# A change to a kernel

A Trainium2 kernel in raw Bass. Each change is traced through the code before it is run; then its result is given, and at the end why.

## The inputs

From the reference program:

~~~python
D_MODEL = 1024
BATCH = 1
SEQ = 512
DEPTH = 2
N_MIXERS = 3
ROPE_THETA = 500000.0
NORM_EPS = 1e-6
BLOCK = 128
NEG_INF = -1e30
SWA_HEADS = 16
SWA_KV_HEADS = 4
SWA_HEAD_DIM = D_MODEL // SWA_HEADS
SWA_GROUP = SWA_HEADS // SWA_KV_HEADS
SWA_WINDOW = 128
SWA_ROT = SWA_HEAD_DIM // 4
RWKV_HEAD_DIM = 64
RWKV_HEADS = D_MODEL // RWKV_HEAD_DIM
RWKV_DECAY_LORA = 64
RWKV_A_LORA = 64
RWKV_GATE_LORA = 160
RWKV_GN_EPS = 64e-5
MLA_HEADS = 16
MLA_NOPE = 64
MLA_ROPE = 32
MLA_V = 64
MLA_Q_LORA = 384
MLA_KV_LORA = 256
FFN_DIM = 2816
CONV_WIDTH = 3
F32 = jnp.float32
DEPTH_2 = 1
N_MEM = 256
A_HEADS = 4
A_HEAD_DIM = 64
A_V_DIM = 2 * A_HEAD_DIM
B_GROUPS = ((128, 1), (512, 4), (2048, 16))
B_HEADS_PER_GROUP = 4
B_HEAD_DIM = 128
C_HEADS = 4
C_HEAD_DIM = 128
N_BRANCHES = 3
BRANCH_WIDTH = 512
D_FF = -(-8 * D_MODEL // (3 * 256)) * 256
Q_BLOCK = 128
EPS = 1e-6
ALIBI_MAX_BIAS = 8.0
A_QK_COLS = A_HEADS * 2 * A_HEAD_DIM
A_V_COLS = A_HEADS * A_V_DIM
D_IN = sum(IN_SIZES)
def setup_inputs(seed=0):
    out = dict(first_inputs(seed))
    for name, value in second_inputs(seed + 1).items():
        if name != "x":
            out[name + "_2"] = value
    return out
def setup_inputs(seed=0):
    import zlib
    import numpy as np
    out = dict(_drawn_inputs(seed))
    spreads = {}
    factors = {'swa_q_gain': 6.419,
     'swa_k_gain': 5.587,
     'swa_sinks': 8.0,
     'rwkv_w1': 4.434,
     'rwkv_w2': 4.402,
     'rwkv_lnx_b': 7.229,
     'norm_mix_2': 4.928,
     'b_gate_2': 8.0,
     'a_q_norm_2': 8.0,
     'a_k_norm_2': 8.0,
     'a_lambda_q2_2': 44.368,
     'a_lambda_k2_2': 200.0,
     'a_subln_2': 29.43,
     'b_q_norm_2': 8.0,
     'b_k_norm_2': 8.0,
     'mem_norm_2': 8.0,
     'c_q_norm_2': 8.0,
     'c_k_norm_2': 8.0,
     'norm_ffn_2': 5.373}
    for name, (base, spread) in spreads.items():
        noise = np.random.default_rng([zlib.crc32(name.encode()), seed]).standard_normal(out[name].shape)
        drawn = base * np.exp(spread * noise) if base else spread * noise
        out[name] = __import__('jax').numpy.asarray(drawn.astype(out[name].dtype))
    for name, factor in factors.items():
        out[name] = (out[name] * factor).astype(out[name].dtype)
    return out
~~~

## The kernel

This version passes the check below. Parts that the changes do not touch are left out, as marked.

~~~python
import math
from contextlib import ExitStack
import numpy as np
import concourse.bass as bass
from concourse import mybir
F32 = mybir.dt.float32
F32R = mybir.dt.float32r
ALU = mybir.AluOpType
ACT = mybir.ActivationFunctionType
AX = mybir.AxisListType
P = 128
T = 512
D = 1024
KT = D // P
TT = T // P
FFN = 2816
FT = FFN // P
# ... lines 18 to 21 left out
SPLITS = 3
LIN_BANKS = 2
C = 64
NC = T // C
KAPPA = math.exp(-0.5)
NEG = -1e30
# ... lines 28 to 57 left out
def constants():
# ... lines 59 to 68 left out
    for h in range(2):
        for i in range(8):
            lo, hi = 64 * h + i, 64 * h + 8 + i
            perm[hi, lo], perm[lo, hi] = -1.0, 1.0
            cos[lo] = cos[hi] = np.cos(ang[i])
            sin[lo] = sin[hi] = np.sin(ang[i])
    c["perm"], c["cos"], c["sin"] = perm, cos, sin
    q, k = p[:, None], p[None, :]
    c["band"] = np.concatenate([np.where(k >= q, 0, NEG), np.zeros((P, P)), np.where(k <= q, 0, NEG)], 1)
    half_, i, t = p[:, None] // 64, p[:, None] % 64, np.arange(64)[None, :]
    before, upto = [], []
    for q in range(2):
        d0 = half_ == q
        before.append(np.where(d0, i < t, i > t))
        upto.append(np.where(d0, i <= t, i >= t))
    after = [np.where(half_ == q, i > t, i < t) for q in range(2)]
    b16, b32 = i // 16 == t // 16, i // 32 == t // 32
    c["lane_mask"] = np.concatenate([m for q in range(2) for m in (upto[q], before[q], upto[q])], 1) * 1.0
    c["diag"] = np.concatenate([before[q] & b16 for q in range(2)], 1) * 1.0
    c["diag_t"] = np.concatenate([after[q] & b16 for q in range(2)], 1) * 1.0
    c["merge"] = np.concatenate([after[q] & m for m in (b32 & ~b16, ~b32) for q in range(2)], 1) * 1.0
    c["eye64"] = (i == t) * 1.0
    r = np.ones((P, T))
    r[:, ::64] = 0
# ... lines 93 to 106 stand in the diff
class Steps:
    def __init__(self, sem, names):
        self.sem, self.names, self.n = sem, list(names), 0
        self.index = {n: i for i, n in enumerate(self.names)}
# ... lines 111 to 116 left out
def program(nc, x_in, mem_in, w_in, vec_in, row_in, const_in, small_in, x_spill, out):
    with ExitStack() as ctx:
        build(nc, ctx, x_in, mem_in, w_in, vec_in, row_in, const_in, small_in, x_spill, out)
def build(nc, ctx, x_in, mem_in, w_in, vec_in, row_in, const_in, small_in, x_spill, out):
# ... lines 121 to 134 left out
    def at(off, *dims):
        n = int(np.prod(dims))
        assert off + n <= TOTAL, off + n
        v = arena[:, off:off + n]
        if len(dims) == 1:
            return v
        if len(dims) == 2:
            return v.rearrange("p (a b) -> p a b", a=dims[0])
        return v.rearrange("p (a b c) -> p a b c", a=dims[0], b=dims[1])
# ... lines 144 to 180 left out
    psum = [banks[:, 512 * i:512 * i + 512] for i in range(8)]
# ... lines 182 to 185 left out
    mxc, denc = tiny[:, 40:52], tiny[:, 52:64]
# ... lines 187 to 216 left out
    copied = sem("copied")
# ... lines 218 to 220 left out
    def bank_of(t):
        return psum[bank_index(t)]
    def wait_bank(pe, t):
        before = [u for u in range(max(0, t - 2 * LIN_BANKS), t) if bank_index(u) == bank_index(t)]
# ... lines 225 to 237 left out
    def split_low(pool, w):
# ... lines 239 to 242 left out
        hi, lo = wsplit[w % SPLITS]
        pool.tensor_tensor(lo[:, 0:n], ring[w % RING][:, 0:n], hi[:, 0:n].bitcast(F32), ALU.subtract).then_inc(w_low, 1)
    units = {}
    def unit_list():
        out_ = []
        def add(ph, **k):
            k["u"] = len(out_)
            out_.append(k)
            units.setdefault(ph, []).append(k)
# ... lines 252 to 261 stand in the diff
                add("c", G=G, first=True, last=True, h=h, qb=qb, lo=0, n=MT, g=0, c=0)
                G += 1
# ... lines 264 to 270 stand in the diff
    M.nsq = at(NORM, 2, 512)
    M.nacc, M.nrs = at(NORM + 1024, 512), at(NORM + 1536, 512)
    o = BASE + 2 * KT * T
    M.score = at(o, NBUF, 512); o += NBUF * 512
    M.q = at(o, KT, T); o += KT * T
# ... lines 276 to 282 left out
    M.rs = at(o, 2, 512); o += 1024
# ... lines 284 to 294 left out
    F.rs = at(o, 512); o += 512
    assert o <= NORM, o
    F.acc = at(NORM, 4, 512)
    B = Mem()
    o = BASE + 2 * KT * T
    B.score = at(o, NBUF, 512)
    B.oT = pair(o, 4, T); o += NBUF * 512
    B.sq = at(o, 2, 512); o += 1024
    B.stmp = at(o, 2, 512); o += 1024
    B.mix = at(o, KT, T); o += KT * T
    B.gs = at(o, 2, 512); o += 1024
    B.tmp = at(o, 512); o += 512
    B.O4 = at(o, TT, 512); o += TT * 512
    B.aq = at(o, 4, T)
    B.ak = at(o + 2048, 4, T)
    B.av = at(o + 4096, TT, 512)
    B.biasA = at(o + 6144, 4, 896)
    B.tA = at(o + 9728, 128)
    B.dist = at(o + 9856, 896)
    assert o + 9856 + 896 <= NORM, o
# ... lines 315 to 321 stand in the diff
    B.mem = at(o + 4096, KT, N_MEM)
    B.memn = pair(o + 6144, KT, N_MEM)
    B.mixed = pair(o, KT, T)
    B.pts = at(NORM, 2, 512)
    B.rs = at(NORM + 1024, 2, 512)
# ... lines 327 to 330 left out
    for name, n in [("swa_q", 8), ("swa_k", 4), ("a_q", 4), ("a_k", 4), ("a_o", 4)] + \
            [(f"b_{w}{h}", 3) for h in range(4) for w in "qk"] + [("c_k", 4), ("c_q", 4)]:
        hn[name] = nh
        nh += n
    HN_SQ, HN_ST, HN_RS, HN_Q, HN_PERM, HN_OUT = (sem(n) for n in (
        "hn_squared", "hn_summed", "hn_rsqrt", "hn_scaled", "rope_permuted", "rope_done"))
    for name, h0 in hn.items():
        for i, t in enumerate(tiles_of.get(name, [])):
            release[t] = (HN_Q, h0 + i + 1)
# ... lines 340 to 367 left out
    for L in range(3):
        for n, t in enumerate(tiles_of[f"up{L}"]):
            release[t] = (up_scaled, 44 * L + n + 1)
    gate_done, mix_done = sem("gate_done"), sem("mix_done")
    for b in range(3):
        for n, t in enumerate(tiles_of[f"mix{b}"]):
# ... lines 374 to 377 left out
    NGAIN = {"tok0": ("norm_tok", 0), "tok1": ("norm_tok", 8), "ch0": ("norm_ch", 0), "ch1": ("norm_ch", 8),
# ... lines 379 to 383 left out
    kp_full = sem("kp_full")
    TURN0 = {"a_o": 0, "b_o": 4, "c_o": 8}
    OUT_BANK = {"a_o": 5, "b_o": 2, "c_o": 2}
    x_saved, x_back = sem("x_saved"), sem("x_back")
# ... lines 388 to 393 stand in the diff
    SW_S, SW_M, SW_N, SW_P, SW_R, SW_L, SW_PT, SW_C, SW_O = (sem(n) for n in (
        "swa_scores", "swa_max", "swa_neg_max", "swa_probs", "swa_norm", "swa_scaled", "swa_turned", "swa_copied", "swa_out"))
    DA_S, DA_M, DA_N, DA_P, DA_R, DA_L, DA_PT, DA_C, DA_V, DA_D = (sem(n) for n in (
        "diff_scores", "diff_max", "diff_neg_max", "diff_probs", "diff_factor", "diff_joined", "diff_turned", "diff_copied",
# ... lines 398 to 400 left out
    PAIRS = [(i, qb, max(0, qb - 1), min(TT - 1, qb + 1) - max(0, qb - 1) + 1) for i in range(8) for qb in range(TT)]
    DIFFS = [(h, qb) for h in range(4) for qb in range(TT)]
    two_of = lambda v, s: v[:, 2 * s:2 * s + 2]
    bias_ready = sem("bias_ready")
# ... lines 405 to 418 left out
    def act_split(act, name, i, src, dst):
        s0, source, v0 = SG[name]
        if source is not None:
            act.wait_ge(source, v0 + i + 1)
        act.activation(dst[0], src((s0 + i) % 2), ACT.Copy).then_inc(act_high, 1)
    def dve_split(dve, name, i, src, dst):
        s0 = SG[name][0]
        dve.wait_ge(act_high, s0 + i + 1)
        dve.tensor_tensor(dst[1], src((s0 + i) % 2), dst[0].bitcast(F32), ALU.subtract).then_inc(act_low, 1)
# ... lines 428 to 434 left out
        def link(ins):
            n[0] += 1
            ins.then_inc(s, 1)
            eng.wait_ge(s, n[0])
# ... lines 439 to 472 left out
    R.U = [at(o + 256 * i, 2, 2, C) for i in range(2)]; o += 512
# ... lines 474 to 477 left out
    R.X = at(o, 2, C); o += P
# ... lines 479 to 495 left out
    G = [tmp[11], rn]
# ... lines 497 to 499 left out
    N_KP = 1
# ... lines 501 to 522 left out
    PI, PJ, PX, PP = psum[0:2], psum[2:4], psum[4:6], psum[6:8]
# ... lines 524 to 532 left out
    def pe_rwkv(pe, tile, two_tiles, turn_values):
# ... lines 534 to 537 left out
        def lora(j, n, bank):
            d = int(n[2])
            src, i = (R.w1h, 0) if n[:2] == "sw" else (R.a1h, 1)
# ... lines 541 to 551 left out
        def turn_y(j, n, bank):
            od.wait(pe, j, "bp" if n == "bt" else "yn")
            for t in range(TT):
                src = R.bp[:, t * P:(t + 1) * P] if n == "bt" else R.Y[j % 2][0][:, t, :, :].rearrange("p a b -> p (a b)")
                mm = pe.transpose(bank[:, t * P:(t + 1) * P], src, ident)
            op.inc(mm, n)
        def aux(i, q):
            j, slot = i // TT, 2 * (i % TT) + q
            bank = PP[1]
# ... lines 561 to 619 left out
        def square(i, h, s):
# ... lines 621 to 623 left out
            else:
                a2.wait(pe, i, f"S{s - 1}_{h}")
                src = R.P2 if s == 2 else R.P4
# ... lines 627 to 633 left out
        def grow(i, h, s):
            u = lambda r, q: R.U[i % 2][r, h, q, :]
            if s == 2:
                d2.wait(pe, i, f"M_{h}")
                g2.wait(pe, i, f"U1_{h}")
                lhs = half_of(R.P2, h, 1)
            elif s == 3:
                d2.wait(pe, i, f"U2_{h}")
                lhs = half_of(R.P4, h, 1)
            elif s == 4:
                d2.wait(pe, i, f"U3_{h}")
                lhs = lambda r, q: R.D[r, h, q, :]
            else:
                a2.wait(pe, i, f"Q{s - 4}_{h}")
                lhs, u = half_of(R.P2, h, 1), half_of(R.P2, h, 0)
            p2.inc(product(PI[h], 0, lhs, u), f"U{s}_{h}")
        def merge(i, h, m):
# ... lines 651 to 653 left out
            d2.wait(pe, i, f"U{m + 3}_{h}")
# ... lines 655 to 678 left out
        def solve(it, q):
            c, st = it % TT, 2 * it + q
            d2.wait(pe, it, "U6_1")
            dc.wait(pe, st, "X")
# ... lines 683 to 691 left out
        def advance_state(it, q):
            c, st = it % TT, 2 * it + q
            ac.wait(pe, st, "SA")
            last = c == TT - 1 and q == 1
# ... lines 696 to 736 left out
        pe.wait_ge(kp_full, 16 * N_KP)
# ... lines 738 to 787 left out
    def act_rwkv(act, link, copy_tiles):
# ... lines 789 to 820 left out
        def sigmoid(j, n, bank):
            d = int(n[2])
            dst, bias = (sw, "w0") if n[:2] == "sw" else (sa, "a0")
# ... lines 824 to 829 left out
        def factor(j, n):
# ... lines 831 to 836 left out
            rd.wait(act, j, f"G{d}")
# ... lines 838 to 896 left out
        for i in range(ITERS + 1):
# ... lines 898 to 906 left out
            def outputs(q):
                it = i - 1
                pc.wait(act, 2 * it + q, "Y")
                for p in range(2):
                    d, ch, n = lane(it % TT, q, p)
                    o_ = act.activation(R.Y[it // TT % 2][d][hf(p), ch, :, :], both_x[hf(p), :, C:2 * C], ACT.Copy)
# ... lines 913 to 978 left out
    def pool_rwkv(pool, advance, advance_tiles, load_back):
# ... lines 980 to 1011 left out
        pool.dma_start(kp_rw, const_in[:, sum(CONST_SIZE[:2]):sum(CONST_SIZE[:3])]).then_inc(kp_full, 16)
# ... lines 1013 to 1022 left out
        pool.wait_ge(kp_full, 16 * N_KP)
# ... lines 1024 to 1055 left out
    def dve_rwkv(dve, link, move_values):
# ... lines 1057 to 1068 left out
        for i, (name, mu) in enumerate(VARIANTS):
            for kt in range(KT):
                n_ = KT * i + kt
                to = R.stmp[:, (SG["xv"][0] + n_) % 2, :]
                if i == 0:
                    normed(kt)
                    dve.wait_ge(kept_ready, kt + 1)
                    dve.scalar_tensor_tensor(to, s[:, kt, :], hmv[:, kt:kt + 1], to, ALU.mult, ALU.add).then_inc(xv_ready, 1)
                else:
# ... lines 1078 to 1080 left out
                    dve.scalar_tensor_tensor(to, s[:, kt, :], vcol("mu", 8 * mu + kt), h[:, kt, :],
                                             ALU.mult, ALU.add).then_inc(xv_ready, 1)
# ... lines 1083 to 1170 left out
        dve.wait_ge(kp_full, 16 * N_KP)
# ... lines 1172 to 1240 left out
        for i in range(ITERS + 1):
# ... lines 1242 to 1244 left out
            def add_u(s):
                for h in range(2):
                    p2.wait(dve, i, f"U{s}_{h}")
# ... lines 1248 to 1252 left out
                dc.inc(dve.tensor_tensor(R.X, both_x[:, :, 0:C], R.TK[it % 2][:, :, 2 * P + C * q:2 * P + C * q + C], ALU.add), "X")
# ... lines 1254 to 1335 left out
    def _(pe):
        def tile(t, rhs, gate=None, mid=None):
            wait_bank(pe, t)
            for p, (b0, n) in zip(pieces_of[t], cut(kts_of[t])):
                pe.wait_ge(w_low, p + 1)
                hi, lo = wsplit[p % SPLITS]
                for b in range(n):
# ... lines 1343 to 1346 left out
                    dst = bank_of(t)[:, 0:x[0].shape[-1]]
# ... lines 1348 to 1358 left out
        def two_tiles(t, rhs, gate):
# ... lines 1360 to 1363 left out
            for kt in range(KT):
# ... lines 1365 to 1367 left out
                for u, p in halves:
                    hi, lo = wsplit[p % SPLITS]
# ... lines 1370 to 1381 left out
        def rope_turn(H):
            pe.wait_ge(HN_Q, H + 1)
# ... lines 1384 to 1389 left out
        def turn_values(name, f, src):
            v0, c0 = VT[name]
            v = v0 + f
            pe.wait_ge(copied, c0 + f + 1)
            if v >= 2:
                pe.wait_ge(v_moved, v - 1)
            if f < 2 and name in ("b_v1", "b_v2", "b_v3"):
                pe.wait_ge(AT_D, units["b" + str(int(name[-1]) - 1)][-1]["G"] + 1)
# ... lines 1398 to 1400 left out
        def project(names, rhs, gate=None, first=None):
            seq = [(name, f, t, N_MEM if name in ("c_k", "c_v") else T) for name in names
                   for f, t in enumerate(tiles_of[name])]
            def small(i):
                if i == 0 and first:
                    first()
                if 1 <= i <= len(seq):
                    name, f, _, width = seq[i - 1]
# ... lines 1409 to 1415 left out
            for i, (name, f, t, _) in enumerate(seq):
# ... lines 1417 to 1419 left out
        def norm(name, width=T):
            n = NORMS.index(name)
            pe.wait_ge(N_ACC, (KT - 1) * (n + 1))
            pe.matmul(psum[7][:, 0:width], ones, M.nacc[:, 0:width], start=True, stop=False)
            pe.wait_ge(N_SQ, KT * n)
            pe.matmul(psum[7][:, 0:width], ones, M.nsq[:, (KT - 1) % 2, 0:width], start=False, stop=True).then_inc(N_ST, 1)
        def attend(ph):
            us = units[ph]
            L = LAG[ph]
            A = att(ph)
            def scores(U):
                u, q, h, c, g = U["u"], U["qb"], U["h"], U["c"], U["g"]
                if u >= 3:
                    pe.wait_ge(AT_P if ph == "c" else AT_M, u - 2)
                ks = slice(U["lo"] * P, (U["lo"] + U["n"]) * P)
# ... lines 1435 to 1442 stand in the diff
                pe.wait_ge(AT_P, u + 1)
                if u >= 2:
                    pe.wait_ge(AT_C, u - 1)
                for b in range(U["n"]):
                    mm = pe.transpose(psum[5 + u % 2][:, b * P:(b + 1) * P], A.score[:, u % NBUF, b * P:(b + 1) * P], ident)
                mm.then_inc(AT_PT, 1)
            def pv(U):
                u, h = U["u"], U["h"]
                pe.wait_ge(AT_C, u + 1)
                if U["first"] and U["G"] >= 1:
                    pe.wait_ge(AT_D, U["G"])
                for b in range(U["n"]):
# ... lines 1455 to 1462 stand in the diff
            last = {"c": "c_q"}.get(ph, f"b_k{ph[-1]}")
            pe.wait_ge(HN_Q, hn[last] + len(tiles_of[last]))
            for s in range(len(us) + L + 1):
                if s < len(us):
# ... lines 1467 to 1469 left out
                if s == L + 1:
                    v = {"c": "c_v"}.get(ph, f"b_v{ph[-1]}")
# ... lines 1472 to 1477 left out
        def attend_swa():
            pe.wait_ge(HN_OUT, hn["swa_k"] + 4)
            lin_banks_left("swa_v")
            for s in range(len(PAIRS) + 4):
                if s < len(PAIRS):
                    i, qb, lo, n = PAIRS[s]
# ... lines 1484 to 1490 left out
                if 0 <= r < len(PAIRS):
                    i, qb, lo, n = PAIRS[r]
# ... lines 1493 to 1503 left out
                if 0 <= r < len(PAIRS):
                    i, qb, lo, n = PAIRS[r]
# ... lines 1506 to 1514 left out
        def attend_diff():
            pe.wait_ge(HN_Q, hn["a_k"] + 4)
            lin_banks_left("a_v")
            for s in range(len(DIFFS) + 4):
                if s < len(DIFFS):
                    h, qb = DIFFS[s]
# ... lines 1521 to 1538 left out
                if 0 <= r < len(DIFFS):
                    h, qb = DIFFS[r]
# ... lines 1541 to 1547 left out
        def turn_out(name, src, n, after=None):
            for f in range(n):
                if f >= 2:
                    if name == "a_o":
                        pe.wait_ge(HN_Q, hn[name] + f - 1)
# ... lines 1553 to 1571 left out
        project(["swa_q", "swa_k", "swa_v"], lambda name: h_split, gate=lambda kt: wait_split(pe, "tok0", kt), first=first_norm)
# ... lines 1573 to 1613 left out
    def _(act):
        link = linker(act, act_chain)
        def advance(t):
            for p in pieces_of[t]:
                split_high(act, p + SPLITS)
        def hn_tiles(name, n, group, width=T, src=None):
            h0 = hn[name]
            s = att(name)
            for i in range(n):
                H = h0 + i
                if src is None:
                    t = tiles_of[name][i]
                    if s is M:
                        act.wait_ge(swa_normed, H + 1)
                        bank = M.u[:, H % 2, :]
                    else:
                        wait_tile(act, t)
                        bank = bank_of(t)
                else:
                    bank = src(i)
                if H >= 2:
                    act.wait_ge(HN_ST, H - 1)
                act.activation(s.sq[:, H % 2, 0:width], bank[:, 0:width], ACT.Square).then_inc(HN_SQ, 1)
                if src is None:
                    advance(t)
                act.wait_ge(HN_ST, H + 1)
                if H >= 2:
                    act.wait_ge(HN_Q, H - 1)
                r = s.rs[:, H % 2, 0:width]
                link(act.activation(r, psum[2 + H % 2][:, 0:width], ACT.Ln, bias=EPS, scale=1.0 / group))
                act.activation(r, r, ACT.Exp, bias=ZB, scale=-0.5).then_inc(HN_RS, 1)
        def copy_tiles(name, dst, func=ACT.Copy, only=None, buffers=2):
            for k, t in enumerate(tiles_of[name]):
                if only is not None and k != only:
                    continue
                wait_tile(act, t)
                if name in VT:
                    v = VT[name][0] + k
# ... lines 1652 to 1658 stand in the diff
            if name != "mem":
                act.wait_ge(x_ready, NXB[name] + j + 1)
            if j >= 2:
                act.wait_ge(N_ACC, (KT - 1) * n + j - 1)
# ... lines 1663 to 1666 left out
            act.activation(M.nsq[:, j % 2, 0:width], src[:, j, :], ACT.Square).then_inc(N_SQ, 1)
        def norm(name, width=T, dst=None, tmp=None, to=M.nrs):
            n = NORMS.index(name)
            act.wait_ge(N_ST, n + 1)
            r = to[:, 0:width]
            link(act.activation(r, psum[7][:, 0:width], ACT.Ln, bias=EPS, scale=1.0 / D))
            act.activation(r, r, ACT.Exp, bias=ZB, scale=-0.5).then_inc(N_RS, 1)
            if dst is not None:
                for j in range(KT):
                    act_split(act, name, j, lambda p: tmp[:, p, 0:width], dst[j])
        def x_high(name, j):
            g, o_ = NGAIN[name]
            act.activation(HS[j][0], xT[:, j, :], ACT.Identity, bias=ZB, scale=vcol(g, o_ + j)).then_inc(act_high, 1)
# ... lines 1680 to 1691 left out
        def attend(ph):
            us = units[ph]
            L = LAG[ph]
            A = att(ph)
            for s in range(len(us) + L + 1):
                if 0 <= s - L < len(us):
                    U = us[s - L]
# ... lines 1699 to 1707 left out
                if s < len(us) and us[s]["last"]:
                    U = us[s]
                    act.wait_ge(AT_N, U["G"] + 1)
                    nm = negm[:, U["G"] % 4:U["G"] % 4 + 1]
                    for V in [w for w in us if w["G"] == U["G"]]:
                        v, w = V["u"], V["n"] * P
                        if ph == "c":
                            if v >= NBUF:
                                act.wait_ge(AT_PT, v - NBUF + 1)
                            src = psum[2 + v % 3][:, 0:w]
                        else:
                            src = A.score[:, v % NBUF, 0:w]
                        act.activation(A.score[:, v % NBUF, 0:w], src, ACT.Exp, bias=nm,
                                       accum_out=denc[:, v % 12:v % 12 + 1]).then_inc(AT_P, 1)
        def attend_swa():
            for s in range(len(PAIRS) + 6):
# ... lines 1724 to 1733 left out
                if s < len(PAIRS):
# ... lines 1735 to 1737 left out
                    for e in range(2):
                        u = (2 * s + e) % NBUF
                        p_ = act.activation(M.score[:, u, 0:n * P], M.score[:, u, 0:n * P], ACT.Exp,
                                            bias=negm[:, 2 * (s % 2) + e:2 * (s % 2) + e + 1],
# ... lines 1742 to 1747 left out
        def attend_diff():
            for s in range(len(DIFFS) + 4):
# ... lines 1750 to 1757 left out
                if s < len(DIFFS):
                    act.wait_ge(DA_N, s + 1)
                    for e in range(2):
                        u = 2 * (s % 4) + e
                        p_ = act.activation(B.score[:, u, :], B.score[:, u, :], ACT.Exp,
                                            bias=negm[:, 2 * (s % 2) + e:2 * (s % 2) + e + 1],
                                            accum_out=denc[:, 2 * (s % 6) + e:2 * (s % 6) + e + 1])
                    p_.then_inc(DA_P, 1)
# ... lines 1766 to 1772 stand in the diff
                i, g = n // 2, n % 2
                c, m = 44 * L + n, FT * L + i
                advance(t)
                if L < 2:
# ... lines 1777 to 1779 left out
                    col = L * 132 + 44 + g * FT + i
                    act.activation(F.acc[:, c % 4, :], F.up[:, n % 2, :], ACT.Identity,
                                   bias=vcol("conv_b", L * 44 + g * FT + i), scale=vcol("conv_w", col)) \
# ... lines 1783 to 1799 left out
        act.dma_start(kc, const_in[:, 0:CONST_SIZE[0]]).then_inc(loaded, 16)
# ... lines 1801 to 1811 left out
        act.dma_start(kp_swa, const_in[:, CONST_SIZE[0]:CONST_SIZE[0] + CONST_SIZE[1]]).then_inc(rope_full, 16)
# ... lines 1813 to 1826 left out
        for i in range(2):
            act.wait_ge(sem("lam_dot"), i + 1)
            act.activation(lamt[:, i:i + 1], lamt[:, i:i + 1], ACT.Exp, bias=ZB).then_inc(sem("lam_exp"), 1)
        def values(name, width=T):
# ... lines 1831 to 1838 left out
        def o_bank(i):
            if i:
                act_split(act, "a_o", i - 1, lambda p: B.stmp[:, p, :], B.oT[i - 1])
            act.wait_ge(turned, TURN0["a_o"] + i + 1)
            return psum[OUT_BANK["a_o"] + i % 2]
        hn_tiles("a_o", 4, P, src=o_bank)
        act_split(act, "a_o", 3, lambda p: B.stmp[:, p, :], B.oT[3])
        def mix(b):
            for n, t in enumerate(tiles_of[f"mix{b}"]):
                f = n // 2
                advance(t)
                if n % 2 == 0:
                    wait_tile(act, t)
                    m = 8 * b + f
                    if m >= 2:
                        act.wait_ge(mix_done, m - 1)
                    act.activation(B.gs[:, m % 2, :], bank_of(t)[:, :], ACT.Sigmoid,
                                   bias=vcol("b_gate", b * 8 + f)).then_inc(gate_done, 1)
                    if b == 1 and f < 4:
                        if f == 0:
                            act.wait_ge(kp_full, 16 * (N_KP + 2 + 12))
                        square("mem", 2 * f, B.mem, N_MEM)
                        square("mem", 2 * f + 1, B.mem, N_MEM)
                    if b == 1 and f == 6:
                        act.preload_act_table_set("natural_log_exp_and_others")
                        norm("mem", N_MEM, dst=B.memn, tmp=B.stmp)
                    if b == 2 and f:
                        act_split(act, "mixed", f - 1, lambda p: B.stmp[:, p, :], B.mixed[f - 1])
            if b == 2:
                act_split(act, "mixed", KT - 1, lambda p: B.stmp[:, p, :], B.mixed[KT - 1])
            act.preload_act_table_set("natural_log_exp_and_others")
        mix(0)
        for h in range(4):
            hn_tiles(f"b_q{h}", 3, P)
            hn_tiles(f"b_k{h}", 3, P)
            values(f"b_v{h}")
            attend(f"b{h}")
        out_high("b_o", 4, B.oT)
        mix(1)
        hn_tiles("c_k", 4, P, width=N_MEM)
# ... lines 1879 to 1886 left out
    def _(pool):
        link = linker(pool, pool_chain)
        def add_square(name, j, width=T):
# ... lines 1890 to 1900 left out
            else:
                pool.wait_ge(N_ACC, i)
                pool.tensor_tensor(a, a, s, ALU.add).then_inc(N_ACC, 1)
# ... lines 1904 to 1907 left out
        def advance(*names):
            for name in names:
                advance_tiles(tiles_of[name])
# ... lines 1911 to 1918 left out
        def add_first(j):
            pool.wait_ge(x_odd if j % 2 else x_even, j // 2 + 1)
            if j == 1:
                pool.tensor_tensor(M.nacc, M.score[:, 0, :], M.score[:, 1, :], ALU.add).then_inc(N_ACC, 2)
            else:
                pool.wait_ge(N_ACC, j)
                pool.tensor_tensor(M.nacc, M.nacc, M.score[:, j, :], ALU.add).then_inc(N_ACC, 1)
# ... lines 1926 to 1935 left out
        advance("up0")
# ... lines 1937 to 1942 left out
        pool_rwkv(pool, advance, advance_tiles, load_back)
        stream_tiles("rw_o", "ch1")
        advance("up1")
        stream_tiles("down1", "mix")
        dist0 = sum(CONST_SIZE[:3])
        pool.wait_ge(act_low, SG["mix"][0] + KT)
        pool.dma_start(B.dist, const_in[:, dist0:dist0 + 896]).then_inc(kp_full, 16)
        pool.wait_ge(kp_full, 16 * (N_KP + 1))
        for h in range(4):
            pool.tensor_scalar(B.biasA[:, h, :], B.dist, -SLOPE_A[h], None, ALU.mult).then_inc(bias_ready, 1)
        advance("a_q", "a_k", "a_v")
# ... lines 1954 to 1967 stand in the diff
        for n, t in enumerate(tiles_of["mix1"]):
            for p in pieces_of[t]:
                split_low(pool, p + SPLITS)
            if n % 2 and n < KT:
                add_square("mem", n - 1, N_MEM)
                add_square("mem", n, N_MEM)
        advance("c_k", "c_v", "c_q")
        advance("mix2")
        stream_tiles("out", "ffn")
        advance("up2", "down2")
    @block.vector
    def _(dve):
        link = linker(dve, dve_chain)
        def norm(name, src=xT, dst=None, tmp=None, width=T):
            n = NORMS.index(name)
            g, o_ = NGAIN[name]
# ... lines 1984 to 1994 left out
        def swa_heads():
            tiles = tiles_of["swa_q"] + tiles_of["swa_k"]
            out_ = [M.q[:, i, :] for i in range(KT)] + [M.k[:, i, :] for i in range(4)]
            def scale(H):
                if H >= 2:
                    dve.wait_ge(HN_Q, H - 1)
                wait_tile(dve, tiles[H])
                dve.tensor_tensor(M.u[:, H % 2, :], bank_of(tiles[H]), M.nrs, ALU.mult).then_inc(swa_normed, 1)
            def rotate(H):
                dve.wait_ge(HN_Q, H + 1)
# ... lines 2005 to 2010 left out
                dve.tensor_tensor(d, d, tw, ALU.add).then_inc(HN_OUT, 1)
            def value(k):
                t = tiles_of["swa_v"][k]
                wait_tile(dve, t)
                dve.tensor_tensor(M.pts[:, (VT["swa_v"][0] + k) % 2, :], bank_of(t), M.nrs, ALU.mult).then_inc(copied, 1)
            for H in range(len(tiles)):
                scale(H)
                dve.wait_ge(HN_RS, H + 1)
                dve.scalar_tensor_tensor(M.qn[:, H % 2, :], M.u[:, H % 2, :], gq if H < KT else vcol("swa_k"), M.rs[:, H % 2, :],
                                         ALU.mult, ALU.mult).then_inc(HN_Q, 1)
# ... lines 2021 to 2025 left out
        def hn_tiles(name, n, gain, dst, width=T, src=None, after=None):
            h0 = hn[name]
            s = att(name)
            for i in range(n):
                H = h0 + i
                dve.wait_ge(HN_RS, H + 1)
# ... lines 2032 to 2039 stand in the diff
                after(n - 1)
        def move_values(name, dst, only=None):
            for f in range(len(tiles_of[name])):
                if only is not None and f != only:
                    continue
                v = VT[name][0] + f
                dve.wait_ge(v_turned, v + 1)
                d = dst(f)
# ... lines 2048 to 2054 stand in the diff
            dve.scalar_tensor_tensor(HS[j][1], xT[:, j, :], vcol(g, o_ + j), HS[j][0].bitcast(F32), ALU.mult, ALU.subtract) \
               .then_inc(act_low, 1)
        def add_x(name, scaled=None):
            for k, t in enumerate(tiles_of[name]):
                wait_tile(dve, t)
                dve.tensor_tensor(xT[:, k, :], bank_of(t)[:, :], xT[:, k, :], ALU.add).then_inc(x_ready, 1)
# ... lines 2061 to 2064 left out
        def attend(ph):
            us = units[ph]
            L = LAG[ph]
            A = att(ph)
            if ph != "c":
                dve.wait_ge(bias_ready, 4 + 3 * (int(ph[-1]) + 1))
            for s in range(len(us) + L + 2):
                r = s - L - 2
                if 0 <= r < len(us) and us[r]["last"]:
                    U = us[r]
                    u, g4, h, qb = U["u"], U["G"] % 4, U["h"], U["qb"]
                    dve.wait_ge(AT_V, u + 1)
                    d, ri = dn[:, g4:g4 + 1], rinv[:, g4:g4 + 1]
                    dc = denc[:, u % 12:u % 12 + 1]
# ... lines 2079 to 2086 stand in the diff
                    U = us[s]
                    u, w, g4 = U["u"], U["n"] * P, U["G"] % 4
                    dve.wait_ge(AT_S, u + 1)
                    mx = mxc[:, u % 12:u % 12 + 1]
                    bank = psum[2 + u % 3][:, 0:w]
                    if ph == "c":
                        dve.tensor_reduce(mx, bank, AX.X, ALU.max).then_inc(AT_M, 1)
                    else:
# ... lines 2095 to 2101 stand in the diff
                        dve.wait_ge(AT_M, u + 1)
                        nm = negm[:, g4:g4 + 1]
# ... lines 2104 to 2111 stand in the diff
                if s < len(PAIRS):
                    i, qb, lo, n = PAIRS[s]
                    o_ = (lo - qb + 1) * P
                    dve.wait_ge(SW_S, s + 1)
                    if s >= 4:
                        dve.wait_ge(SW_PT, 2 * (s - 3))
                    for e in range(2):
                        c = 2 * (s % 6) + e
                        m_ = dve.tensor_tensor_reduce(out=M.score[:, (2 * s + e) % NBUF, 0:n * P],
                                                      in0=PAIR_BANKS[s % 2][e][:, 0:n * P], in1=band[:, o_:o_ + n * P], scale=1.0,
                                                      scalar=3 * NEG, op0=ALU.add, op1=ALU.max, accum_out=mxc[:, c:c + 1])
                    m_.then_inc(SW_M, 1)
                    dve.wait_ge(SW_M, s + 1)
                    nm, sink = two_of(negm, s % 2), nsink[:, 2 * i:2 * i + 2]
                    link(dve.scalar_tensor_tensor(nm, two_of(mxc, s % 6), -1.0, sink, ALU.mult, ALU.min))
                    dve.scalar_tensor_tensor(two_of(sinkm, s % 2), sink, -1.0, nm, ALU.mult, ALU.add).then_inc(SW_N, 1)
# ... lines 2128 to 2142 left out
        def attend_diff():
            dve.wait_ge(bias_ready, 4)
            for s in range(len(DIFFS) + 6):
                r = s - 5
                if 0 <= r < len(DIFFS):
                    h, qb = DIFFS[r]
# ... lines 2149 to 2151 left out
                if s < len(DIFFS):
                    h, qb = DIFFS[s]
                    o_ = 384 - 128 * qb
# ... lines 2155 to 2164 left out
                    dve.tensor_scalar(two_of(negm, s % 2), two_of(mxc, s % 6), -1.0, None, ALU.mult).then_inc(DA_N, 1)
                r = s - 1
                if 0 <= r < len(DIFFS):
# ... lines 2168 to 2174 left out
                    first, second = (B.score[:, 2 * (r % 4) + e, :] for e in range(2))
                    dve.scalar_tensor_tensor(first, second, dn[:, r % 4:r % 4 + 1], first, ALU.mult, ALU.add).then_inc(DA_L, 1)
        def ffn(L):
# ... lines 2178 to 2180 left out
            def taps(n):
# ... lines 2182 to 2186 left out
                dve.scalar_tensor_tensor(a[:, 0:T - 1], b[:, 1:T], vcol("conv_w", L * 132 + 88 + g * FT + i),
                                         a[:, 0:T - 1], ALU.mult, ALU.add).then_inc(conv_done, 1)
# ... lines 2189 to 2202 left out
            for n, t in enumerate(tiles):
# ... lines 2204 to 2208 left out
                dve.tensor_tensor(F.up[:, n % 2, :], bank_of(t), F.rs, ALU.mult).then_inc(up_scaled, 1)
# ... lines 2210 to 2234 left out
        dve.tensor_scalar(gb, vcol("b_q"), B_SCALE, None, ALU.mult)
        dve.tensor_scalar(gc, vcol("c_q"), B_SCALE, None, ALU.mult)
        dve.tensor_scalar(lamt[:, 2:3], vcol("a_q"), SWA_SCALE, None, ALU.mult)
        dve.tensor_scalar(omka, vec[:, VEC["k_a"]:VEC["k_a"] + 8], -1.0, 1.0, ALU.mult, ALU.add).then_inc(setup_done, 1)
# ... lines 2239 to 2250 left out
        for i in range(2):
            a = ROW_LAM + 128 * i
            dve.tensor_tensor_reduce(out=tiny[:, 128:192], in0=rows[:, a:a + 64], in1=rows[:, a + 64:a + 128], scale=1.0,
                                     scalar=0.0, op0=ALU.mult, op1=ALU.add, accum_out=lamt[:, i:i + 1]).then_inc(sem("lam_dot"), 1)
# ... lines 2255 to 2264 left out
        def mix(b):
            def low(f):
                dve_split(dve, "mixed", f, lambda p: B.stmp[:, p, :], B.mixed[f])
            for f in range(KT):
# ... lines 2269 to 2273 left out
                if b == 0:
                    dve.tensor_tensor(B.mix[:, f, :], bank_of(t)[:, :], g, ALU.mult).then_inc(mix_done, 1)
                else:
# ... lines 2277 to 2280 left out
                    dve.tensor_tensor(d, B.mix[:, f, :], B.tmp, ALU.add).then_inc(mix_done, 1)
# ... lines 2282 to 2355 left out
def _vectors(a):
    col = lambda v: np.asarray(v).reshape(-1, P).T
# ... lines 2358 to 2366 left out
    return np.ascontiguousarray(np.concatenate([parts[n] for n, _ in _VEC], axis=1))
# ... lines 2368 to 2393 left out
~~~

## The check

Each version is built for the chip and then run in the instruction-level simulator with its race detector on. The run must end, and the outputs must be finite and agree with the reference within bounds. A version can fail by a data race, a semaphore race, a deadlock, NaN or inf, wrong values, a read of memory that it has not written, or a refusal by the build. The simulator fills memory that was never written with NaN and refuses most reads of bytes that still belong to an earlier tile.

## Change 1, to the kernel above

~~~diff
--- before.py
+++ after.py
@@ -93,14 +93,18 @@
     c["reset"] = r
     j = np.arange(896)[None, :] - 384 - p[:, None]
     c["dist"] = np.abs(j) * 1.0
-    for g, r in enumerate((1, 4, 16)):
-        c[f"dist{g}"] = np.where((j % r == 0) & (np.abs(j) <= 64 * r), np.abs(j), -NEG)
+    col = np.arange(896)[None, :]
+    j = 4 * (col % P - p[:, None]) + col // P - 3
+    c["dist0"] = np.where(np.abs(j) <= 64, np.abs(j), -NEG)
+    j = 4 * (p[None, :] - p[:, None])
+    c["dist1"] = np.where(np.abs(j) <= 64 * 4, np.abs(j), -NEG)
+    c["dist2"] = np.where((j % 16 == 0) & (np.abs(j) <= 64 * 16), np.abs(j), -NEG)
     return {n: np.ascontiguousarray(a, dtype=np.float32) for n, a in c.items()}
 CONST_SETS = [["ident", "ones", "blk", "half"], ["perm", "cos", "sin", "band"],
               ["lane_mask", "diag", "diag_t", "merge", "eye64", "reset"], ["dist", "dist0", "dist1", "dist2"]]
 CONST_W = {"ident": P, "ones": P, "blk": P, "half": 2, "perm": P, "cos": T, "sin": T, "band": 3 * P,
            "lane_mask": 6 * 64, "diag": P, "diag_t": P, "merge": 2 * P, "eye64": 64, "reset": T,
-           "dist": 896, "dist0": 896, "dist1": 896, "dist2": 896}
+           "dist": 896, "dist0": 896, "dist1": P, "dist2": P}
 CONST_SIZE = [sum(CONST_W[n] for n in s) for s in CONST_SETS]
 SLOPE_A = [2.0 ** (-8.0 * (i + 1) / 4) for i in range(4)]
 SLOPE_B = [2.0 ** (-8.0 * (i + 1) / 12) for i in range(12)]
@@ -252,10 +256,8 @@
         G = 0
         for h in range(4):
             for qb in range(TT):
-                for g in range(3):
-                    r = (1, 2, 4)[g]
-                    lo, hi = max(0, qb - r), min(TT - 1, qb + r)
-                    add(f"b{h}", G=G, first=g == 0, last=g == 2, h=h, qb=qb, lo=lo, n=hi - lo + 1, g=g, c=0)
+                add(f"b{h}", G=G, first=True, last=False, h=h, qb=qb, lo=0, n=TT, g=0, c=0)
+                add(f"b{h}", G=G, first=False, last=True, h=h, qb=qb, lo=0, n=2, g=1, c=0)
                 G += 1
         for h in range(4):
             for qb in range(TT):
@@ -264,7 +266,7 @@
         return out_
     ALLU = unit_list()
     NBUF = 8
-    LAG = {"c": 2, "b0": 5, "b1": 5, "b2": 5, "b3": 5}
+    LAG = {"c": 2, "b0": 3, "b1": 3, "b2": 3, "b3": 3}
     class Mem:
         pass
     M = Mem()
@@ -315,7 +317,7 @@
     B.bq = at(o, 3, T)
     B.bk = at(o + 1536, 3, T)
     B.bv = at(o + 3072, TT, 384)
-    B.biasB = at(o + 4608, 3, 896)
+    B.biasB = [at(o + 4608, 896), at(o + 4608 + 896, 2 * P)]
     B.cq = at(o, 4, T)
     B.ck = at(o + 2048, 4, N_MEM)
     B.cv = at(o + 3072, MT, 512)
@@ -388,6 +390,10 @@
     setup_done, tiny_ready = sem("setup_done"), sem("tiny_ready")
     vec_full, rope_full = sem("vec_full"), sem("rope_full")
     x_even, x_odd = sem("x_even_squared"), sem("x_odd_squared")
+    by_class = lambda v: v.rearrange("p (m c) -> p c m", c=TT)
+    in_classes = lambda v: v.rearrange("p (c m) -> p c m", c=TT)
+    by_token = lambda v: v.rearrange("p (c m) -> p m c", c=TT)
+    in_tokens = lambda v: v.rearrange("p (m c) -> p m c", c=TT)
     AT_S, AT_M, AT_N, AT_P, AT_PT, AT_C, AT_V, AT_D = (sem(n) for n in (
         "scores_ready", "score_max", "neg_max", "probs_ready", "probs_turned", "probs_copied", "pv_done",
         "attn_out"))
@@ -1435,8 +1441,12 @@
                 qs = slice(q * P, (q + 1) * P)
                 if ph == "c":
                     lhs, rhs = B.cq[:, h, qs], B.ck[:, h, ks]
+                elif g == 0:
+                    lhs, rhs = B.bq[:, 0, qs], B.bk[:, 0, ks]
                 else:
-                    lhs, rhs = B.bq[:, g, qs], B.bk[:, g, ks]
+                    pe.matmul(psum[2 + u % 3][:, 0:P], B.bq[:, 1, qs], B.bk[:, 1, qs], start=True, stop=True)
+                    pe.matmul(psum[2 + u % 3][:, P:2 * P], B.bq[:, 2, qs], B.bk[:, 2, qs], start=True, stop=True).then_inc(AT_S, 1)
+                    return
                 pe.matmul(psum[2 + u % 3][:, 0:U["n"] * P], lhs, rhs, start=True, stop=True).then_inc(AT_S, 1)
             def turn(U):
                 u = U["u"]
@@ -1455,8 +1465,10 @@
                     kb = U["lo"] + b
                     if ph == "c":
                         v = B.cv[:, kb, h * P:(h + 1) * P]
+                    elif U["g"] == 0:
+                        v = B.bv[:, kb, 0:P]
                     else:
-                        v = B.bv[:, kb, U["g"] * P:(U["g"] + 1) * P]
+                        v = B.bv[:, U["qb"], (b + 1) * P:(b + 2) * P]
                     mm = pe.matmul(psum[7][:, 0:v.shape[-1]], A.pts[:, u % 2, b * P:(b + 1) * P], v,
                                    start=U["first"] and b == 0, stop=U["last"] and b == U["n"] - 1)
                 mm.then_inc(AT_V, 1)
@@ -1652,7 +1664,10 @@
                     if v >= buffers:
                         act.wait_ge(v_turned, v - buffers + 1)
                 d, m = dst(k)
-                act.activation(d, bank_of(t)[0:m, 0:d.shape[-1]], func).then_inc(copied, 1)
+                src = bank_of(t)[0:m, 0:d.shape[-1]]
+                if name.startswith("b_v"):
+                    d, src = in_classes(d), by_class(src)
+                act.activation(d, src, func).then_inc(copied, 1)
                 advance(t)
         def square(name, j, src, width=T):
             n = NORMS.index(name)
@@ -1766,7 +1781,11 @@
         def out_high(name, n, dst):
             for f in range(n):
                 act.wait_ge(turned, TURN0[name] + f + 1)
-                act_split(act, name, f, lambda p: psum[OUT_BANK[name] + f % 2][:, :], dst[f])
+                bank = psum[OUT_BANK[name] + f % 2]
+                if name == "b_o":
+                    act_split(act, name, f, lambda p: by_token(bank), [in_tokens(d) for d in dst[f]])
+                else:
+                    act_split(act, name, f, lambda p: bank, dst[f])
         def ffn(L):
             norm(("ch0", "ch1", "ffn")[L], to=F.rs)
             for n, t in enumerate(tiles_of[f"up{L}"]):
@@ -1954,14 +1973,13 @@
         advance("mix0")
         for h in range(4):
             pool.wait_ge(DA_D if h == 0 else AT_M, len(DIFFS) if h == 0 else units[f"b{h - 1}"][-1]["u"] + 1)
+            for b, a, n in ((0, dist0 + 896, 896), (1, dist0 + 2 * 896, 2 * P)):
+                pool.dma_start(B.biasB[b], const_in[:, a:a + n]).then_inc(kp_full, 16)
+            advance(f"b_q{h}")
+            pool.wait_ge(kp_full, 16 * (N_KP + 1 + 2 * (h + 1)))
             for g in range(3):
-                a = dist0 + 896 * (g + 1)
-                pool.dma_start(B.biasB[:, g, :], const_in[:, a:a + 896]).then_inc(kp_full, 16)
-            advance(f"b_q{h}")
-            pool.wait_ge(kp_full, 16 * (N_KP + 1 + 3 * (h + 1)))
-            for g in range(3):
-                pool.tensor_scalar(B.biasB[:, g, :], B.biasB[:, g, :], -SLOPE_B[4 * g + h], None, ALU.mult) \
-                    .then_inc(bias_ready, 1)
+                part = B.biasB[0] if g == 0 else B.biasB[1][:, (g - 1) * P:g * P]
+                pool.tensor_scalar(part, part, -SLOPE_B[4 * g + h], None, ALU.mult).then_inc(bias_ready, 1)
             advance(f"b_k{h}", f"b_v{h}")
         pool.wait_ge(AT_V, units["b3"][-1]["u"] + 1)
         pool.dma_start(B.mem, mem_in.rearrange("p (k t) -> p k t", k=KT)).then_inc(kp_full, 16)
@@ -2032,8 +2050,10 @@
                 bank = bank_of(tiles_of[name][i]) if src is None else src(i)
                 if after:
                     dve_free(dve, name, i)
-                dve.scalar_tensor_tensor(dst(i), bank[:, 0:width], gain, s.rs[:, H % 2, 0:width], ALU.mult, ALU.mult) \
-                   .then_inc(HN_Q, 1)
+                d, v, r = dst(i), bank[:, 0:width], s.rs[:, H % 2, 0:width]
+                if name.startswith("b_"):
+                    d, v, r = in_classes(d), by_class(v), by_class(r)
+                dve.scalar_tensor_tensor(d, v, gain, r, ALU.mult, ALU.mult).then_inc(HN_Q, 1)
                 if after and i:
                     after(i - 1)
             if after:
@@ -2048,7 +2068,11 @@
                 dve.tensor_copy(d, psum[6 + v % 2][:, 0:d.shape[1] * P].rearrange("p (a b) -> p a b", b=P)).then_inc(v_moved, 1)
         def out_low(name, n, dst):
             for f in range(n):
-                dve_split(dve, name, f, lambda p: psum[OUT_BANK[name] + f % 2][:, :], dst[f])
+                bank = psum[OUT_BANK[name] + f % 2]
+                if name == "b_o":
+                    dve_split(dve, name, f, lambda p: by_token(bank), [in_tokens(d) for d in dst[f]])
+                else:
+                    dve_split(dve, name, f, lambda p: bank, dst[f])
         def x_low(name, j):
             g, o_ = NGAIN[name]
             dve.wait_ge(act_high, SG[name][0] + j + 1)
@@ -2079,8 +2103,8 @@
                     if ph == "c":
                         link(dve.reciprocal(ri, dc))
                     else:
-                        a = (u - 2) % 12
-                        link(dve.tensor_reduce(d, denc[:, a:a + 3], AX.X, ALU.add))
+                        a = (u - 1) % 12
+                        link(dve.tensor_reduce(d, denc[:, a:a + 2], AX.X, ALU.add))
                         link(dve.reciprocal(ri, d))
                     dve.tensor_scalar(B.O4[:, qb, h * P:(h + 1) * P], psum[7][:, 0:P], ri, None, ALU.mult).then_inc(AT_D, 1)
                 if s < len(us):
@@ -2095,7 +2119,7 @@
                         if u >= NBUF:
                             dve.wait_ge(AT_PT, u - NBUF + 1)
                         o_ = 384 - 128 * U["qb"] + U["lo"] * P
-                        bias = B.biasB[:, U["g"], o_:o_ + w]
+                        bias = B.biasB[0][:, o_:o_ + w] if U["g"] == 0 else B.biasB[1]
                         dve.tensor_tensor_reduce(out=A.score[:, u % NBUF, 0:w], in0=bank, in1=bias, scale=1.0,
                                                  scalar=3 * NEG, op0=ALU.add, op1=ALU.max, accum_out=mx).then_inc(AT_M, 1)
                     if U["last"]:
@@ -2104,8 +2128,8 @@
                         if ph == "c":
                             dve.tensor_scalar(nm, mx, -1.0, None, ALU.mult).then_inc(AT_N, 1)
                         else:
-                            a = (u - 2) % 12
-                            dve.tensor_reduce(nm, mxc[:, a:a + 3], AX.X, ALU.max, negate=True).then_inc(AT_N, 1)
+                            a = (u - 1) % 12
+                            dve.tensor_reduce(nm, mxc[:, a:a + 2], AX.X, ALU.max, negate=True).then_inc(AT_N, 1)
         def attend_swa():
             band = kview(kp_swa, 1, "band")
             for s in range(len(PAIRS) + 7):
~~~

### Trace

1. The hunks, in order.
 - Constants: `dist0` becomes a class-ordered table of 896 columns; `dist1` and `dist2` become 128-column tables, and `CONST_W` follows.
 - Units: two per (h, qb) instead of three, with n=4 and n=2. LAG for b goes from 5 to 3.
 - `B.biasB`: a list of 896 and 256 columns.
 - Four view lambdas are added.
 - PE scores: g=1 issues two matmuls into one bank. `pv` picks other V slices.
 - `copy_tiles`, `hn_tiles` (dve), `out_high` and `out_low`: strided views for b.
 - Pool: two bias DMAs per head instead of three on `kp_full`; still three scalings.
 - DVE attend: sums and maxima over two slots, new bias operand.

2. Tables. For a g=0 unit, `o_ = 384 - 128*qb + 0`, w=512. Column `o_ + 128*kb + mk` has col % 128 = mk and col // 128 = 3 - qb + kb. So j = 4*(mk - p) + kb - qb, which is the token distance when position c*128+m holds token 4m+c. qb=0 reads 384..895 and qb=3 reads 0..511, both inside 896. A dilation of 4 or 16 stays within one class, so a 128x128 table suffices. The |j|<=256 limit and the j%16 test reproduce the old masks.

3. Constant offsets. Set 3 is laid out dist, dist0, dist1, dist2 at dist0, +896, +1792, +1920. The DMAs read `dist0 + 896` for 896 and `dist0 + 2*896` for 256. Both match, and the scaling slices `(g-1)*P` select 0..127 and 128..255.

4. Space for biasB: o+4608 to o+5760, against o+7296 before. It shrinks, so no new overlap appears. `B.mem` at o+4096..6144 still overlaps it, and its load follows `pool.wait_ge(AT_V, units["b3"][-1]["u"] + 1)`.

5. Layout of q, k, v. `in_classes(d)` and `by_class(v)` are both [p, 4, 128], and r is permuted the same way, so Q and K land class by class. The V copy does likewise before its transpose, so `B.bv[:, kb]` holds class kb. For g=1, b=0 uses columns 128..255 and b=1 uses 256..383 of class qb, matching the keys `qs`. The output returns through `by_token(bank)` [p, 128, 4] into `in_tokens(d)` [p, 128, 4]. These shapes agree.

6. Do the two matmuls with `start=True` in one bank spoil each other? The Trainium skill's PSUM page says a starting matmul clears the written bits of the bank and not its data. The columns are disjoint and neither accumulates later, so columns 0..127 survive. Only the second increments AT_S; the tensor engine page gives matmuls completion in program order. This closes.

7. Counters per unit. b now has 4*4*2 = 32 units; c starts at u=32. The last unit of a group has odd u: u=1 gives a=0, u=11 gives a=10, u=31 gives (30)%12=6, and a+2 never exceeds 12. All three slots formerly summed are now two, both written by `accum_out`. AT_M rises once per unit.

8. LAG 3. At s=5, DVE handles unit 5-3-2=0, which is not last; at s=6 it takes unit 1 and waits AT_V 2. If PE does turning at s-L and pv one later, which its loop bound `len(us) + L + 1` suggests, pv(1) comes at PE trip 5, whose scores need only AT_M 3. Turn(2) there needs AT_P 3, which ACT gives at its trip 3 after AT_N. No cycle appears there. The dispatch lines inside those loops are left out. Score buffer u%8 at u=8 waits AT_PT 1, long met.

9. bias_ready. Four increments for A, then three per head; DVE waits `4 + 3*(h+1)`: 7, 10, 13, 16. The scalings still give three per head, so these waits match. Overwriting biasB for the next head waits AT_M of the previous head's last unit, 8, 16, 24.

10. kp_full. The count, with each DMA adding 16:
 - kp_rw load: 1, with N_KP = 1, total 16.
 - `B.dist`: total 32, and the wait `16 * (N_KP + 1)` = 32 matches.
 - Head 0: two DMAs, total 64; the wait `16 * (N_KP + 1 + 2*1)` = 64. Head 1: 96. Head 3: 16*(2+8) = 160.
 - `B.mem`: total 176.
 
 Who waits for `B.mem`? ACT in `mix(b)`, at b==1 and f==0: `act.wait_ge(kp_full, 16 * (N_KP + 2 + 12))`, which is 16*15 = 240. Does any hunk edit that line? None does: the ACT hunks cover `copy_tiles` and `out_high` only. Before the change the count was 1+1+12+1 = 15, reaching exactly 240; the 12 was three bias DMAs times four heads. Now it stops at 176.

11. Could another increment supply the missing 64? The printed increments are those in step 10. The old threshold equalled the printed total through `B.mem` exactly, so no earlier unseen one belongs in it. After the mem load the pool runs the `mix1` loop, whose `add_square("mem", ...)` is paired with ACT's `square("mem", ...)`, which comes after the stuck wait. ACT never issues the square, so pool cannot get past adding it. PE's mem norm needs N_ACC, and the mixing of DVE needs further gates from ACT. The left-out tile streaming on pool is not seen, but it is not shown to touch `kp_full`.

12. Remaining places. `B.oT` shares bytes with `B.score`; its writer still waits `turned` as before. The bitcast of `in_tokens(d)` keeps the element size and a contiguous pattern. Strided PSUM reads at 4-byte elements are legal for both ScalarE and VectorE. For c, u=32 takes bank 4 and waits AT_P 30, already met by b's 32 units.

13. Weighing. The reordering of classes, the tables and the two-slot sums hold. The one fault found is certain on every schedule: ACT waits for `kp_full` 240 while all issued DMAs give 176, met at the start of `mix(1)` before any output is finished. No earlier race or build refusal follows from the printed lines. The forecast is that the run stops with ACT waiting for ever.

Verdict before the run: it deadlocks (chance of passing: 3 in 100).

### Result

The version deadlocked.

~~~text
DeadlockException: Deadlock detected!
simulate(): machine quiescent with 8 timeline(s) still parked — deadlock:
  Core 0: ACT is stuck at I-24423 (EventSemaphore, just before kernel.py:1682): kp_full (Sem135) is 176 and must be >= 240. Everything found on this core that adds to it has run; PL I-26233 (DMACopy, kernel.py:1985) is the last in program order.
  Core 0: SP is stuck at I-757 (DMACopy, kernel.py:1334): weights_low (Sem107) is 262 and must be >= 263. PL I-26237 (TensorTensor, kernel.py:248) would add 1, but PL is stuck at it; 115 more instructions would add to it.
  Core 0: PE is stuck at I-17267 (EventSemaphore, just before kernel.py:1355): gate_done (Sem123) is 9 and must be >= 10. ACT I-24435 (Activation, kernel.py:1874) would add 1, but comes 8 instructions after I-24423, where ACT is stuck; 14 more instructions would add to it.
  Core 0: DVE is stuck at I-30911 (TensorTensor, kernel.py:2301): gate_done (Sem123) is 9 and must be >= 10. ACT I-24435 (Activation, kernel.py:1874) would add 1, but comes 8 instructions after I-24423, where ACT is stuck; 14 more instructions would add to it.
  Core 0: PL is stuck at I-26237 (TensorTensor, kernel.py:248): weights_high (Sem106) is 262 and must be >= 263. ACT I-24429 (Activation, kernel.py:241) would add 1, but comes 4 instructions after I-24423, where ACT is stuck; 115 more instructions would add to it.
~~~

## Trying a fix

Step 10 found this: ACT is stuck with `kp_full` at 176 against `act.wait_ge(kp_full, 16 * (N_KP + 2 + 12))`, which is 240. With two bias DMAs for each of four heads, the term 12 has to be 8, so that the wait names 16 * 11 = 176.

~~~diff
--- before.py
+++ after.py
@@ -1876,5 +1876,5 @@
                     if b == 1 and f < 4:
                         if f == 0:
-                            act.wait_ge(kp_full, 16 * (N_KP + 2 + 12))
+                            act.wait_ge(kp_full, 16 * (N_KP + 2 + 8))
                         square("mem", 2 * f, B.mem, N_MEM)
                         square("mem", 2 * f + 1, B.mem, N_MEM)
~~~

The wait becomes 176, exactly the count the message shows reached, and still covers `B.mem` because every earlier bias DMA was waited for before it. All four b heads already ran in the failing run without a reported race. The risk left is what follows: the memory branch, the final values, and the strided `b_o` path, whose numbers were never compared. The c units keep their old ring indices only in part, starting at 32. Chance of passing: 77 in 100.

The patched version passed the check.

The run confirms that 176 is reachable and that nothing later in the simulated run fails, the memory branch and the final values included; the patched version was not run on a chip. The patch cures the fault: ACT still waits for `B.mem`, since the full total needs that load. It gives up no overlap and no part of the change. No other printed wait on `kp_full` still counts three bias loads per head.

## Why change 1 failed

The rule comes from the code and the message: a wait for at least a count can be met only if the increments issued on its semaphore reach that count. Before the change, three bias loads for each head made the literal 12 exact, so ACT's wait both could be met and covered `B.mem`. The change corrected Pool's own wait but left this literal.

A chip would hang too (not run): the Trainium skill's page on debugging hangs lists unsatisfiable semaphore waits as a cause.

The trace in hindsight. The forecast before the first run was right. Step 10 decided it, with the recounted totals and the observation that no ACT hunk edits the wait. Step 11 names Pool's `add_square` as blocked; that holds, but the message shows Pool stopping sooner, in `split_low`, waiting for `weights_high`. Step 11's doubt about unseen increments is settled by "Everything found on this core that adds to it has run". Step 8 rested partly on left-out dispatch lines; the patched version, which keeps the LAG of 3, shows no stall there under the simulator. Its pass also showed no second fault.

To carry over. When a change alters how many DMAs or other instructions add to a cumulative semaphore, or by how much, recompute every later wait on that semaphore, on all engines, including literal counts in lines the diff leaves alone.
